# Two-layer hybrid backbone: attention, recurrent branches and feed-forward with adaptive conditioning

A Trainium2 kernel in Tile, and a series of changes to it. Each change is traced through the code, then its result is given.

The kernel runs `DEPTH = 2` layers over 768 tokens, 256 of context and 512 latent, held feature-major in four `xr` tiles. Apart from the conditioning weights `wada`, weights arrive by DMA through `wload`, which splits each into a high and a low F32R part, and three matmuls per product accumulate in PSUM. Attention is emitted unit by unit with `attend_s` and `attend_v`, while a `Stream` generator places projection granules between the units. SBUF tiles share slots by tag (`k3` 16, `ta` 5, `tf` 3, `k4` 4, and one per `k6` role), and PSUM has two slots each for `bulk`, `mx` and the two-bank `s2`. The scheduler derives the semaphores from each tile's accesses, and it hands a slot to the next tile of the tag once all accesses of the earlier one are done.

## The inputs

The reference program's inputs, by name, type and shape:

~~~text
x: float32 [1, 512, 1024]
c: float32 [1, 1024]
ctx: float32 [1, 256, 1024]
c_ctx: float32 [1024]
w_ada: float32 [2, 1024, 6144]
b_ada: float32 [2, 6144]
g_norm1: float32 [2, 1024]
g_norm2: float32 [2, 1024]
w_in: float32 [2, 1024, 3096]
sink_a: float32 [2, 4]
g_q_b: float32 [2, 64]
g_k_b: float32 [2, 64]
b_igate: float32 [2, 2, 4]
b_fgate: float32 [2, 2, 4]
g_mlstm: float32 [2, 256]
conv_w: float32 [2, 3, 768]
conv_b: float32 [2, 768]
a_log: float32 [2, 2, 4]
dt_bias: float32 [2, 2, 4]
d_skip: float32 [2, 4]
g_ssm: float32 [2, 256]
w_out: float32 [2, 1024, 1024]
w_ff1: float32 [2, 1024, 4096]
w_ff2: float32 [2, 4096, 1024]
g_final: float32 [1024]
~~~

## The kernel

This version passes the check below. Parts that the changes do not touch are left out, as marked.

~~~python
from contextlib import ExitStack
import concourse.bass as bass
import concourse.tile as tile
from concourse import mybir
from concourse._compat import with_exitstack
F32 = mybir.dt.float32
F32R = mybir.dt.float32r
I32 = mybir.dt.int32
BF16 = mybir.dt.bfloat16
AF = mybir.ActivationFunctionType
ALU = mybir.AluOpType
AX = mybir.AxisListType
PSUM = bass.MemoryType.PSUM
DRAM = bass.MemoryType.DRAM
P = 128
NL = 512
NX = 256
NT = NX + NL
NJ = NT // P
DEPTH = 2
EPS = 1e-6
BIG = 1e30
LN2 = 0.6931471805599453
C_BADA, C_G1, C_G2, C_CW, C_CB, C_GM, C_GS, C_GB, C_GF = 0, 48, 56, 64, 82, 88, 90, 92, 94
NPC = 102
R_SINK, R_GATE, R_ALOG, R_DSK = 0, 4, 28, 36
NPR = 40
K_ID, K_LE, K_GE, K_HI = 0, 128, 256, 384
NCST = 386
G_CQ, G_CK, G_CO, G_DX, G_DB, G_DC, G_CV, G_AQ, G_ABK, G_BQ, G_ABV = range(11)
FILL_D = ((1.0, 0.75, 0.42, 1.0, 4.6), (0.24, 0.75, 1.15, 0.7, 5.2))
FILL_C = ((0.5, 0.75, 1.0, 2.0), (0.57, 0.75, 1.3, 3.2))
FILL_CB = ((2.3, 0.4, 2.0, 4.0, 2.72), (0.67, 0.34, 1.34, 4.0, 0.94))
FILL_A = ((2.94, 4.67), (5.1, 7.62))
ORDERS = ([0, 1, 2, 3, 4, 5], [1, 0, 5, 4, 3, 2])
@with_exitstack
def tile_hybrid_backbone(ctx, tc, xin, cin, wada, wopen, win0, win, wout, wf1, wf2, pcol, prow, cst, rope, out):
    nc = tc.nc
    V, S, G, TE, SY = nc.vector, nc.scalar, nc.gpsimd, nc.tensor, nc.sync
    sb = ctx.enter_context(tc.tile_pool(name="sb", bufs=1))
    ps = ctx.enter_context(tc.tile_pool(name="ps", bufs=1, space=PSUM))
    dr = ctx.enter_context(tc.tile_pool(name="dr", bufs=1, space=DRAM))
    cnt = [0]
    def T(shape, dt=F32, tag=None, bufs=1, name=None):
        cnt[0] += 1
        nm = f"{name or tag}_{cnt[0]}"
        return sb.tile(list(shape), dt, tag=tag or nm, bufs=bufs, name=nm)
    slots = [0]
    def k6(role, shape, dt=F32, name="k6"):
        return T(shape, dt, f"k6_{slots[0][role]}", 1, name)
    def k3(shape, dt=F32R, name="k3"):
        return T(shape, dt, "k3", 16, name)
    def k4(shape, dt=F32, name="k4"):
        return T(shape, dt, "k4", 4, name)
    def ta(shape, dt=F32, name="ta"):
        return T(shape, dt, "ta", 5, name)
    def tf(shape, dt=F32, name="tf"):
        return T(shape, dt, "tf", 3, name)
    def th_(shape, dt=F32, name="th"):
        return T(shape, dt, "th", 4, name)
    def sm(shape, tag, dt=F32, bufs=1):
        return T(shape, dt, "s_" + tag, bufs, tag)
    def pt(shape, tag, bufs):
        cnt[0] += 1
        return ps.tile(list(shape), F32, tag=tag, bufs=bufs, name=f"{tag}_{cnt[0]}")
    def bulk(shape=(P, 512)):
        return pt(shape, "bulk", 2)
    def mx(shape=(P, 512)):
        return pt(shape, "mx", 2)
    def s2():
        return pt((P, 2, 512), "s2", 2)
    def mm(o, l, r, start=True, stop=True):
        return TE.matmul(o, lhsT=l, rhs=r, start=start, stop=stop)
    def act(o, i, f, bias=None, scale=1.0, accum=None):
        kw = {}
        if bias is not None:
            kw["bias"] = bias
        if accum is not None:
            kw["accum_out"] = accum
        return S.activation(o, i, f, scale=scale, **kw)
    def tt(o, a, b, op):
        return V.tensor_tensor(o, a, b, op)
    def ts(o, a, s1, s2_, op0, op1=None):
        if op1 is None:
            return V.tensor_scalar(o, a, s1, None, op0)
        return V.tensor_scalar(o, a, s1, s2_, op0, op1)
    def stt(o, a, s, b, op0, op1):
        return V.scalar_tensor_tensor(o, a, s, b, op0, op1)
    def bc(ap, shape, axis=-1):
        return ap.unsqueeze(len(ap.shape) if axis == -1 else axis).to_broadcast(list(shape))
    cs = T((P, NCST), name="cst")
    cc = sm((P, 8, 2), "cc")
    slots[0] = tuple(range(12))
    xr = [k6(r, (P, 2, NT), name="x") for r in (3, 9, 10, 11)]
    pcs = [T((P, NPC), name="pcol") for _ in range(DEPTH)]
    prs = [T((P, NPR), name="prow") for _ in range(DEPTH)]
    def load_cols(l):
        SY.dma_start(pcs[l], pcol[l])
        SY.dma_start(prs[l], prow[l:l + 1, :].to_broadcast([P, NPR]))
    for q in range(4):
        SY.dma_start(xr[q], xin[:, 2 * q:2 * q + 2, :])
        if q == 0:
            SY.dma_start(cc, cin)
        if q == 1:
            SY.dma_start(cs, cst)
        if q == 2:
            load_cols(0)
    ident = cs[:, K_ID:K_ID + P]
    ones = T((P, 1), name="ones")
    G.memset(ones, 1.0)
    onesb = T((P, 1), BF16, name="onesb")
    G.memset(onesb, 1.0)
    zer = T((P, 1), name="zer")
    G.memset(zer, 0.0)
    idb = T((P, P), BF16, name="idb")
    mkp = T((P, P), BF16, name="mkp")
    mkn = T((P, P), BF16, name="mkn")
    mods = [T((P, 2, 48), name="mod") for _ in range(DEPTH)]
    silw = sm((P, 48), "silw")
    V.memset(silw, 0.0)
    sil = silw[:, 0:16].rearrange("p (k v) -> p k v", v=2)
    sth = tf((P, 8, 2), name="sth")
    act(sth, cc, AF.Tanh, scale=0.5)
    ts(sil, cc, 0.5, None, ALU.mult)
    stt(sil, sth, 1.0, sil, ALU.add, ALU.mult)
    V.tensor_copy(idb, ident)
    ts(mkp, cs[:, K_LE:K_LE + P], BIG, -BIG, ALU.mult, ALU.add)
    ts(mkn, cs[:, K_GE:K_GE + P], BIG, -BIG, ALU.mult, ALU.add)
    last_dma = [None]
    def wload(srcs):
        res = []
        for src in srcs:
            _, nk, n = src.shape
            per = 4 if n <= P else 2
            step = per if n <= 256 else 1
            for k in range(0, nk, per):
                h = T((P, per, n), F32R, "wh", 6)
                lo = T((P, per, n), F32R, "wl", 6)
                for q in range(0, per, step):
                    raw = T((P, step, n), F32, "wraw", 4)
                    last_dma[0] = SY.dma_start(raw, src[:, k + q:k + q + step, :]).ins
                    hv, lv = h[:, q:q + step], lo[:, q:q + step]
                    act(hv, raw, AF.Copy)
                    tt(lv, raw, hv.bitcast(F32), ALU.subtract)
                res += [(h[:, q, :], lo[:, q, :]) for q in range(per)]
        return res
    def rsq(out_, src, scale, eps):
        n = src.shape[1]
        v = sm((P, 24), "rv")[:, 0:n]
        y = sm((P, 24), "ry")[:, 0:n]
        w = sm((P, 24), "rw")[:, 0:n]
        ts(v, src, scale, eps, ALU.mult, ALU.add)
        ts(y.bitcast(I32), v.bitcast(I32), -0.5, float(0x5F3759DF), ALU.mult, ALU.add)
        tt(w, y, y, ALU.mult)
        tt(w, w, v, ALU.mult)
        stt(w, w, -10.0 / 3.0, w, ALU.add, ALU.mult)
        stt(y, w, 5.0, y, ALU.add, ALU.mult)
        tt(w, y, y, ALU.mult)
        stt(w, w, -0.5 * 0.375 ** 3, v, ALU.mult, ALU.mult)
        stt(out_, w, 1.5 * 0.375, y, ALU.add, ALU.mult)
    LAT = slice(NX, NT)
    CTX = slice(0, NX)
    MAPS = (tuple(range(12)), (7, 1, 5, 3, 9, 2, 6, 10, 8, 4, 0, 11))
    XOUT_ROLES = (3, 4, 0, 11)
    slots[0] = MAPS[0]
    raw_roles = [0, 1, 2, 4, 5, 6, 7, 8]
    def ada_rows(o, k, w):
        for g in range(4):
            i, m = g % 2, g // 2
            mm(o[32 * g:32 * g + 32, :], silw[:, 2 * (k + i):2 * (k + i) + 32], w[:, i, m * P:(m + 1) * P], k == 0, k == 6)
    def ada_cols(l, cb, row, oc):
        TE.transpose(oc, row, ident)
        r = sm((P, 2, 2), "adr", bufs=2)
        V.tensor_reduce(r, oc.rearrange("p (m g i v) -> p v m g i", m=2, g=2, v=2)[:, :, :, :, 0], AX.X, ALU.add)
        tt(mods[l][:, :, 2 * cb:2 * cb + 2], r,
           pcs[l][:, C_BADA + 2 * cb:C_BADA + 2 * cb + 2].unsqueeze(1).to_broadcast([P, 2, 2]), ALU.add)
    def ada_first(i, cb):
        pt_ = mx((P, 256))
        o, oc = pt_[:, 0:P], pt_[:, P:256]
        for kh in range(2):
            raw = k6(raw_roles[(2 * i + kh) % 8], (P, 4, 256), name="adaw")
            SY.dma_start(raw, wada[0, cb, kh])
            for k in range(0, 4, 2):
                ada_rows(o, 4 * kh + k, raw[:, k:k + 2, :])
        row = T((P, P), F32, "adrow", 2)
        act(row, o, AF.Copy)
        ada_cols(0, cb, row, oc)
    ada0 = {"i": 8, "raws": None, "pend": None}
    def ada0_load():
        cb = ada0["i"]
        if cb < 24 and ada0["raws"] is None:
            ada0["raws"] = [T((P, 2, 256), F32, "ada", 4) for _ in range(4)]
            for q in range(4):
                SY.dma_start(ada0["raws"][q], wada[0, cb, q // 2][:, 2 * (q % 2):2 * (q % 2) + 2, :])
    def ada0_finish():
        if ada0["pend"] is not None:
            cb, row = ada0["pend"]
            ada_cols(0, cb, row, bulk((P, P)))
            ada0["pend"] = None
    def ada0_step():
        ada0_finish()
        cb = ada0["i"]
        if cb >= 24:
            return
        o = bulk((P, P))
        for q in range(4):
            ada_rows(o, 2 * q, ada0["raws"][q])
        row = T((P, P), F32, "adrow", 2)
        act(row, o, AF.Copy)
        ada0.update(i=cb + 1, raws=None, pend=(cb, row))
    ada_state = {"i": 0, "pend": None}
    def ada_finish():
        if ada_state["pend"] is None:
            return
        cb, parts = ada_state["pend"]
# ... lines 216 to 218 left out
        for v in range(nv):
            for m in range(2):
                for t, part in enumerate(parts[v]):
                    mm(ap_[:, v, m:m + 1], part[:, m * P:(m + 1) * P], ones if nv == 2 else onesb, t == 0, t == len(parts[v]) - 1)
        for v in range(nv):
            tt(mods[1][:, v, 2 * cb:2 * cb + 2], ap_[:, v, :], pcs[1][:, C_BADA + 2 * cb:C_BADA + 2 * cb + 2], ALU.add)
    def ada_step():
        ada_finish()
# ... lines 227 to 230 left out
        with tc.high_priority(offset=-1000000):
            acc = k4((P, nv, 2, 256), name="acc")
            for q in range(4):
                w = ta((P, 2, 256), name="adar")
                SY.dma_start(w, wada[1, cb, q // 2][:, 2 * (q % 2):2 * (q % 2) + 2, :])
                for v in range(nv):
                    dst = acc[:, v] if q == 0 else ta((P, 2, 256), name="adap")
                    for r in range(2):
                        act(dst[:, r, :], w[:, r, :], AF.Copy, scale=sil[:, 2 * q + r, v:v + 1])
# ... lines 240 to 253 left out
    def feat(W, m, acts, sl, tile=bulk):
        o = tile((P, sl.stop - sl.start))
        ms = slice(m * P, (m + 1) * P)
        n = len(W)
        for k in range(n):
            h, lo = W[k]
            ah, al = acts[k]
            mm(o, h[:, ms], ah[:, sl], k == 0, False)
            mm(o, h[:, ms], al[:, sl], False, False)
            mm(o, lo[:, ms], ah[:, sl], False, k == n - 1)
        return o
    def tok_group(W, j, acts, n):
# ... lines 266 to 273 left out
        return o
    def split_act(src, h, lo, sl):
        act(h[:, sl], src, AF.Copy)
        tt(lo[:, sl], src, h[:, sl].bitcast(F32), ALU.subtract)
    class Rms:
        def __init__(self, n, group=8, eng=V, tile=tf, late=False):
            self.n, self.nj, self.i, self.group, self.eng, self.tile, self.late = n, n // P, 0, group, eng, tile, late
            self.col, self.parts = None, []
        def add(self, x):
            q = self.tile((P, self.n), name="sq")
# ... lines 284 to 293 left out
        def sums(self):
            for part in self.parts:
                first, last = self.col is None, self.i == 8 and part is self.parts[-1]
                if first:
                    self.col = mx((P, self.nj))
                for i in range(self.nj):
                    mm(self.col[:, i:i + 1], part[:, i * P:(i + 1) * P], ones, first and i == 0, last and i == self.nj - 1)
            self.parts = []
        def row(self):
            self.sums()
            r = sm((P, 4), "rc", bufs=2)[:, 0:self.nj]
            rsq(r, self.col, 1.0 / 1024.0, EPS)
            row = mx((P, self.n))
            for i in range(self.nj):
                mm(row[:, i * P:(i + 1) * P], r[:, i:i + 1].to_broadcast([P, P]), ident)
            return row
    def norm_scale(l, v, g0, sc0, cs_=slice(0, 8)):
        s = sm((P, 8), "sc", bufs=4)
        stt(s[:, cs_], mods[l][:, v, sc0 + cs_.start:sc0 + cs_.stop], 1.0, pcs[l][:, g0 + cs_.start:g0 + cs_.stop], ALU.add, ALU.mult)
        return s
    def norm_chunk(xv, sl, s, sh, row, h, lo, pool=False):
        t = ta((P, sl.stop - sl.start), name="xn")
        stt(t, xv, s, row, ALU.mult, ALU.mult)
        if pool:
            act(t, t, AF.Identity, bias=sh)
            act(h[:, sl], t, AF.Copy)
            G.tensor_tensor(lo[:, sl], t, h[:, sl].bitcast(F32), ALU.subtract)
            return
        act(h[:, sl], t, AF.Identity, bias=sh)
        stt(lo[:, sl], t, sh, h[:, sl].bitcast(F32), ALU.add, ALU.subtract)
    class Stream:
        def __init__(self):
            self.gen, self.credit, self.total = None, 0.0, 0.0
        def start(self, granules, total):
            assert self.gen is None
            self.gen, self.credit, self.total, self.gate = self._run(granules), 0.0, total, None
        def _run(self, granules):
            nxt = granules[0][0]()
            for i, (_, groups, *gate) in enumerate(granules):
                W = nxt
# ... lines 334 to 337 left out
                for g in groups:
                    yield from g(W)
        def fill(self, t):
            self.credit += t
            self.total -= t
            while self.credit > 0 and self.gen is not None:
                if self.gate is not None and not self.gate():
                    return
                self.gate = None
                try:
                    r = next(self.gen)
                except StopIteration:
                    self.gen = None
                    break
                if callable(r):
                    self.gate = r
                else:
                    self.credit -= r
            if self.gen is None:
                self.credit = 0.0
        def flush(self):
            self.fill(1e9)
            assert self.gen is None
# ... lines 361 to 397 left out
    def g_do(f, t=0.05):
        def run(W):
            f()
            yield t
        return run
    xspill = dr.tile([P, 8, NL], F32, name="xspill")
    def new_h():
        return [(k3((P, NT), name="h"), k3((P, NT), name="hl")) for _ in range(8)]
    def norm1(st, sl, v):
        row = st.row()
        s = norm_scale(1, v, C_G1, 8)
        for c in range(8):
            norm_chunk(xr[c // 2][:, c % 2, sl], sl, s[:, c:c + 1], mods[1][:, v, c:c + 1], row, *hs[c], pool=c % 2 == 0)
    def norm_out(st, sl, last):
        row = st.row()
        r = T((P, 2, 256), F32, "ada", 4, "fr")[:, 0, :]
        act(r, row, AF.Copy)
        for q in range(4):
            t = ta((P, 2, 256), name="fin")
            for m in range(2):
                if last and (q, m) not in ((1, 1), (2, 1), (3, 1)):
                    tt(t[:, m, :], xr[q][:, m, sl], row, ALU.mult)
                else:
                    G.tensor_tensor(t[:, m, :], xr[q][:, m, sl], r, ALU.mult)
            SY.dma_start(out[:, 2 * q:2 * q + 2, sl.start - NX:sl.stop - NX], t)
    nst = {}
    for l in range(DEPTH):
        slots[0] = MAPS[l]
        need = l < DEPTH - 1
        pc_, pr_, md = pcs[l], prs[l], mods[l]
        first_tok = [2, 3, 4, 5, 0, 1]
        out_tok = first_tok if need else list(range(2, 6))
        segs_out = [LAT, CTX] if need else [LAT]
        def snake(segs):
            return [(0, sl) for sl in segs] + [(1, sl) for sl in segs[::-1]]
        if l == 0:
            ssq = mx()
            ssr = ta((P, NL), name="ssr")
            G.memset(ssr[64:P, NX:NL], 0.0)
            for q in range(4):
                sq = [k3((P, NT), F32, name="sq") for _ in range(2)]
                for i in range(2):
                    act(sq[i], xr[q][:, i, :], AF.Square)
                for i in range(2):
                    for g, sl in ((i, LAT), (2 + i, CTX)):
                        mm(ssq[32 * g:32 * g + 32, 0:sl.stop - sl.start], ones.to_broadcast([P, 32]), sq[i][:, sl], q == 0, q == 3)
            act(ssr[0:64], ssq[0:64], AF.Copy)
            act(ssr[64:P, 0:NX], ssq[64:P, 0:NX], AF.Copy)
            sst = mx()
            for b in range(4):
                TE.transpose(sst[:, b * P:(b + 1) * P], ssr[:, b * P:(b + 1) * P], ident)
            rj = sm((P, 2, 4), "rj")
            V.tensor_reduce(rj, sst.rearrange("p (b s i w) -> p s b i w", b=4, s=2, i=2)[:, :, :, :, 0], AX.X, ALU.add)
            rjf = rj.rearrange("p s b -> p (s b)")[:, 0:6]
            rsq(rjf, rjf, 1.0 / 1024.0, EPS)
            prow_ = s2()
            for j in range(NJ):
                mm(prow_[:, j // 4, (j % 4) * P:(j % 4 + 1) * P], rjf[:, j:j + 1].to_broadcast([P, P]), ident)
            rowx = k4((P, NT), name="rowx")
            rows = [rowx[:, LAT], rowx[:, CTX]]
            act(rows[0], prow_[:, 0, :], AF.Copy)
            act(rows[1], prow_[:, 1, 0:NX], AF.Copy)
            hs = new_h()
            pav, pf = [s2(), bulk()], [s2(), bulk()]
            def cond(q):
                for i in range(2):
                    ada_first(2 * q + i, (4 + q, q)[i])
            cond(0)
            load_cols(1)
            def stage(q, sl):
                i = 0 if sl is LAT else 1
                s = norm_scale(l, i, C_G1, 8, slice(2 * q, 2 * q + 2))
                for c in (2 * q, 2 * q + 1):
                    norm_chunk(xr[c // 2][:, c % 2, sl], sl, s[:, c:c + 1], md[:, i, c:c + 1], rows[i], *hs[c], pool=c % 2 == 1)
            for q in range(4):
                for sl in (LAT, CTX):
                    stage(q, sl)
                W = wload([wopen[i, q] for i in range(2)])
                WT, WF = W[:2], W[2:]
                if q < 3:
                    cond(q + 1)
                else:
                    ada0_load()
                for k in (2 * q, 2 * q + 1):
                    ah, al = hs[k]
                    h, lo = WT[k % 2]
                    for j in first_tok:
                        o = pav[0][:, (j - 2) // 2, 256 * (j % 2):256 * (j % 2) + 256] if j >= 2 else pav[1][:, 256 * j:256 * j + 256]
                        js = slice(j * P, (j + 1) * P)
                        mm(o, ah[:, js], h, k == 0 and j % 2 == 0, False)
                        mm(o, ah[:, js], lo, False, False)
                        mm(o, al[:, js], h, False, k == 7 and j % 2 == 1)
                    h, lo = WF[k % 2]
                    for m in range(2):
                        ms = slice(m * P, (m + 1) * P)
                        parts = [(pf[0][:, m, :], LAT, k == 0, k == 7),
                                 (pf[1][:, 256 * m:256 * m + 256], CTX, k == 0 and m == 0, k == 7 and m == 1)]
                        for o, sl, first, _ in parts:
                            mm(o, h[:, ms], ah[:, sl], first, False)
                            mm(o, h[:, ms], al[:, sl], False, False)
                        for o, sl, _, last in parts:
                            mm(o, lo[:, ms], ah[:, sl], False, last)
        def granule(g, m=None):
            ms = slice(0, 256) if m is None else slice(m * P, (m + 1) * P)
            return wload([win[l, g, kh][:, :, ms] for kh in range(2)])
        def rotate(pp, g, a, rp):
            qs = tf((P, NL), name="qs")
            for b in range(4):
                o_ = slice(32 * b, 32 * b + 32)
                i_ = slice(32 * (b ^ 1), 32 * (b ^ 1) + 32)
                act(qs[o_], pp[i_], AF.Copy, scale=1.0 if g is None else g[i_])
            G.tensor_tensor(qs, qs, rp[:, 1, :], ALU.mult)
            if g is None:
                tt(a, pp, rp[:, 0, :], ALU.mult)
            else:
                stt(a, pp, g, rp[:, 0, :], ALU.mult, ALU.mult)
            G.tensor_tensor(a, a, qs, ALU.add)
            return a
        def put_q(src, eo, sl):
            E, O = eo[0][:, sl], eo[1][:, sl]
            act(E[0:64], src[0:64], AF.Copy)
            act(O[64:128], src[64:128], AF.Copy)
            tt(E[64:128], src[0:64], E[0:64].bitcast(F32), ALU.subtract)
            tt(O[0:64], src[64:128], O[64:128].bitcast(F32), ALU.subtract)
        def put_k(src, khl_, sl):
            for b in range(2):
                own = slice(64 * b, 64 * b + 64)
                oth = slice(64 - 64 * b, 128 - 64 * b)
                H, L = khl_[b][:, 0, sl], khl_[b][:, 1, sl]
                act(H[own], src[own], AF.Copy)
                tt(L[own], src[own], H[own].bitcast(F32), ALU.subtract)
                V.tensor_copy(H[oth], H[own].bitcast(F32))
                act(L[oth], L[own].bitcast(F32), AF.Copy)
        def load_rope():
            rp = k4((P, 2, NL), name="rope")
            SY.dma_start(rp, rope)
            return rp
        eos, khl = {}, {}
        nsk = sm((P, 4), "nsk")
        ts(nsk, pr_[:, R_SINK:R_SINK + 4], -1.0, None, ALU.mult)
        gb = pc_[:, C_GB:C_GB + 2]
        rq = sm((P, NJ, 4), "rq")
        def attend_s(a, kv, j):
            eo, KH = eos[a, kv], khl[a][kv]
            js = slice(j * P, (j + 1) * P)
            if j < 2:
# ... lines 544 to 546 left out
            else:
                band = [b for b in (j - 1, j, j + 1) if 2 <= b < NJ]
            nk = NX + P * len(band)
            blocks = [0, 1] + band
            b0 = band[0] * P if band else NX
            half = nk // 2 if nk > 512 else nk
            nb = nk // half
# ... lines 554 to 557 left out
            for e in range(2):
                sp = s2()
                q = eo[e][:, js]
                for b in range(nb):
                    segs = []
                    lo_, hi_ = b * half, (b + 1) * half
                    if lo_ < NX:
                        segs.append((0, lo_, min(hi_, NX) - lo_))
                    if hi_ > NX:
                        s0 = max(lo_, NX)
                        segs.append((s0 - lo_, b0 + s0 - NX, hi_ - s0))
                    if len(segs) == 2 and segs[1][1] == segs[0][1] + segs[0][2]:
                        segs = [(0, segs[0][1], segs[0][2] + segs[1][2])]
                    mms = []
                    for part in range(2):
                        for o_, s_, n_ in segs:
                            mms.append((sp[:, b, o_:o_ + n_], q, KH[:, part, s_:s_ + n_]))
                    if a == "A":
                        for i, bl in enumerate(blocks):
                            if bl >= 2 and bl != j:
                                mk = mkp if bl < j else mkn
                                k0, k1 = i * P, (i + 1) * P
                                s0, s1 = max(k0, lo_), min(k1, hi_)
                                if s0 < s1:
                                    mms.append((sp[:, b, s0 - lo_:s1 - lo_], idb, mk[:, s0 - k0:s1 - k0]))
                    for i, (o_, l_, r_) in enumerate(mms):
                        mm(o_, l_, r_, i == 0, i == len(mms) - 1)
                sv = sp[:, 0:nb, 0:half]
                me, de = m1[:, e:e + 1], den[:, e:e + 1]
                hd = 2 * kv + e
                V.tensor_reduce(me, sv, AX.XY, ALU.max)
                if a == "A":
                    ts(me, me, -0.125, nsk[:, hd:hd + 1], ALU.mult, ALU.min)
                    act(es[:, e:e + 1], nsk[:, hd:hd + 1], AF.Exp, bias=me, scale=-1.0)
                    scale = 0.125
                else:
                    scale = rq[:, j, hd:hd + 1]
                    stt(me, me, -1.0, scale, ALU.mult, ALU.mult)
                pr = k4((P, nk), name="pr")
                act(pr.rearrange("p (b n) -> p b n", b=nb), sv, AF.Exp, bias=me, scale=scale, accum=de)
                Ps.append(pr)
            if a == "A":
                tt(den, den, es, ALU.add)
            V.reciprocal(den, den)
            R = th_((P, P), name="R")
            V.tensor_copy(R.rearrange("p (e v) -> p e v", e=2), bc(den, (P, 2, 64)))
            return a, kv, j, blocks, Ps, R
        def attend_v(st, yt, mid, f):
            a, kv, j, blocks, Ps, R = st
            js = slice(j * P, (j + 1) * P)
            pv = mx((P, 512))
            nblk = len(blocks)
            def pv_round(i0, n2, pth, ptl):
                for i in range(n2):
                    bl = blocks[i0 + i]
                    mm(pv[:, 0:256], VS[a][:, kv, bl, :], pth[:, i, :], i0 + i == 0, False)
                    mm(pv[:, 0:256], VS[a][:, kv, bl, :], ptl[:, i, :], False, i0 + i == nblk - 1)
            prev = None
            for i0 in range(0, nblk, 2):
                n2 = min(2, nblk - i0)
                tp = mx((P, n2, 2, P))
                for i in range(n2):
                    for e in range(2):
                        TE.transpose(tp[:, i, e, :], Ps[e][:, (i0 + i) * P:(i0 + i + 1) * P], ident)
                ptl = ta((P, n2, 256), F32R, name="ptl")
                pth = ta((P, n2, 256), F32R, name="pth")
                tpf = tp.rearrange("p i e q -> p i (e q)")
                act(pth, tpf, AF.Copy)
                tt(ptl, tpf, pth.bitcast(F32), ALU.subtract)
                if i0 == 0:
                    mid()
                fill(f)
                if prev is not None:
                    pv_round(*prev)
                prev = (i0, n2, pth, ptl)
            fill(f)
            pv_round(*prev)
            TE.transpose(pv[:, 256:384], R, ident)
            tm = th_((P, P), name="tm")
            act(tm[0:64], pv[64:128, 0:P], AF.Copy)
            act(tm[64:128], pv[0:64, P:256], AF.Copy)
            tt(tm[0:64], pv[0:64, 0:P], tm[0:64], ALU.add)
            tt(tm[64:128], pv[64:128, P:256], tm[64:128], ALU.add)
            tt(yt[:, js], pv[:, 256:384], tm, ALU.mult)
        def attention(a, y, units, first, last, done=None, head=None):
            nf = sum(2 if j < 2 else (4 if a == "B" else 3) for _, j in units) + len(units)
            f = (stream.total - first - last) / nf
            cur = [head or attend_s(a, *units[0])]
            fill(first)
            for i, (kv, j) in enumerate(units):
                st = cur[0]
                def mid():
                    if i + 1 < len(units):
                        cur[0] = attend_s(a, *units[i + 1])
                attend_v(st, y[:, kv, :], mid, f)
                fill(f)
                if done is not None:
                    done(kv, j)
        rp = load_rope()
        VS = {a: k6(r, (P, 2, NJ, P), F32R, name="VS") for a, r in (("A", 4), ("B", 5))}
        khl["A"] = [k6(r, (P, 2, NT), F32R, name="KHL") for r in (6, 7)]
        for m in range(2):
            eo_ = k6((8, 0)[m], (P, 2, NT), F32R, name="EO")
            eos["A", m] = eo_[:, 0], eo_[:, 1]
        def q_a(m, sl, pp):
            put_q(rotate(pp, None, tf((P, NL), name="ra"), rp) if sl is LAT else pp, eos["A", m], sl)
        def v_ab(o, j0, n):
            ov = o.rearrange("p (j a b v) -> p a b j v", a=2, b=2, v=64)
            for ai, a in enumerate("AB"):
                act(VS[a][:, :, j0:j0 + n, 0:64], ov[:, ai], AF.Copy)
                tt(VS[a][:, :, j0:j0 + n, 64:128], ov[:, ai], VS[a][:, :, j0:j0 + n, 0:64].bitcast(F32), ALU.subtract)
        if l == 0:
            xr = None
            W = wload([win[l, G_AQ, kh][:, :, P:256] for kh in range(2)])
            v_ab(pav[1], 0, 2)
            put_k(pf[1][:, 0:256], khl["A"], CTX)
            q_a(0, CTX, pf[1][:, 256:512])
            put_k(rotate(pf[0][:, 0, :], None, tf((P, NL), name="ra"), rp), khl["A"], LAT)
            q_a(0, LAT, pf[0][:, 1, :])
            for i in range(2):
                v_ab(pav[0][:, i, :], 2 + 2 * i, 2)
            for sl in segs_out:
                q_a(1, sl, feat(W, 0, hs, sl, mx))
            ada0_step()
        else:
            W = granule(G_ABV)
            WK = granule(G_ABK, 0)
            pav = s2()
            for k in range(8):
                ah, al = hs[k]
                h, lo = W[k]
                for j in range(2, NJ):
                    o = pav[:, (j - 2) // 2, 256 * (j % 2):256 * (j % 2) + 256]
                    js = slice(j * P, (j + 1) * P)
                    mm(o, ah[:, js], h, k == 0 and j % 2 == 0, False)
                    mm(o, ah[:, js], lo, False, False)
                    mm(o, al[:, js], h, False, k == 7 and j % 2 == 1)
            norm1(nst[0], CTX, 1)
            for q in range(4):
                SY.dma_start(xspill[:, 2 * q:2 * q + 2, :], xr[q][:, :, LAT])
            xr = None
            put_k(rotate(feat(WK, 0, hs, LAT), None, tf((P, NL), name="ra"), rp), khl["A"], LAT)
            for i in range(2):
                v_ab(pav[:, i, :], 2 + 2 * i, 2)
            for j in range(2):
                v_ab(tok_group(W, j, hs, 256), j, 1)
            put_k(feat(WK, 0, hs, CTX), khl["A"], CTX)
            W = granule(G_AQ)
            for m in range(2):
                q_a(m, LAT, feat(W, m, hs, LAT))
        GT = sm((P, NJ, 24), "GT")
        E4 = sm((P, 4, NJ, 8), "E4")
# ... lines 710 to 715 left out
        drows = dr.tile([P, P], F32, name="drows", tag="drows", bufs=2)
        drv = drows.rearrange("(q r) t -> q (r t)", r=32)
        dt = u
        def gates():
            X = th_((P, NJ, 16), name="X")
            ts(u[:, :, 0:8], GT[:, :, 8:16], -1.0, None, ALU.mult)
            V.tensor_copy(u[:, :, 8:16], GT[:, :, 16:24])
            ez = tf((P, 3, NJ, 16), name="ez")
            e, z, q_ = ez[:, 0], ez[:, 1], ez[:, 2]
            stt(e, u, -1.0, u, ALU.mult, ALU.max)
            act(e, e, AF.Exp, scale=-1.0)
            ts(z, e, 2.0, None, ALU.add)
            V.reciprocal(z, z)
            tt(e, e, z, ALU.mult)
            tt(z, e, e, ALU.mult)
            ts(q_, z, 1.0 / 17.0, None, ALU.mult)
            for k in (15, 13, 11, 9, 7, 5, 3):
                stt(q_, q_, 1.0 / k, z, ALU.add, ALU.mult)
            stt(q_, q_, 1.0, e, ALU.add, ALU.mult)
            ts(u, u, 0.0, None, ALU.max)
# ... lines 736 to 756 left out
            R = th_((P, P), name="R")
# ... lines 758 to 764 left out
            RS = th_((P, P), name="RS")
# ... lines 766 to 772 left out
            ME = sm((P, NJ, 8), "ME")
# ... lines 774 to 785 left out
            MR = th_((P, 64), name="MR")
# ... lines 787 to 838 left out
            def run(o):
                if zs_[0] is None:
                    zs_[0] = k6(1, (P, NJ, 256), name="zs")
                tt(GT[:, j, :], o[:, 0:24], pr_[:, R_GATE:R_GATE + 24], ALU.add)
                if j in out_tok:
                    th = tf((P, 256), name="thz")
                    act(th, o[:, 24:280], AF.Tanh, scale=0.5)
                    stt(zs_[0][:, j, :], th, 1.0, o[:, 24:280], ALU.add, ALU.mult)
# ... lines 847 to 877 left out
        def ev_v(j):
            def run(o):
                if "v1" not in kv_t:
                    kv_t["v1"] = k6(0, (P, NJ, 4, 65), name="v1")
                    G.memset(kv_t["v1"][:, :, :, 64:65], 1.0)
                act(kv_t["v1"][:, j, :, 0:64], o.rearrange("p (h v) -> p h v", v=64), AF.Copy)
            return run
        def ev_c(name, role, m, sl, scale):
            def run(o):
                if name not in kv_t:
                    kv_t[name] = k6(role, (P, 2, NT), name=name)
                act(kv_t[name][:, m, sl], o, AF.Copy, scale=scale)
            return run
# ... lines 891 to 928 left out
        def d_raw(j):
            js = slice(j * P, (j + 1) * P)
            raw = mx((P, 2, P))
            for g in range(2):
                mm(raw[:, g, :], fB[:, g, js], fC[:, g, js])
            return raw
        raws = [d_raw(out_tok[0])]
        for ji, j in enumerate(out_tok):
            js = slice(j * P, (j + 1) * P)
            raw = raws[ji]
            CB = k4((P, 2, 4, P), name="CB")
# ... lines 940 to 946 left out
            W_ = ta((P, 4, P), name="W")
# ... lines 948 to 989 left out
        def ev_o(j):
            return lambda o: act(tho[:, j, :], o, AF.Tanh, scale=0.5)
        def norm_b(dst, sl, g, sqs):
            def run(pp):
                sq = tf((P, sl.stop - sl.start), name="bsq")
                act(sq, pp, AF.Square)
                if sl is LAT:
                    rotate(pp, g, dst, rp)
                else:
                    act(dst, pp, AF.Copy, scale=g)
                sqs.append(sq)
            return run
        kcs = {n: sm((P, NJ, 2), "kc" + n) for n in ("k", "q0", "q1")}
        def col_b(n, sl, sqs):
            def run():
                sq = sqs.pop(0)
                nj, j0 = (sl.stop - sl.start) // P, sl.start // P
                kc = bulk((P, nj, 2))
                for i in range(nj):
                    mm(kc[:, i, :], sq[:, i * P:(i + 1) * P], cs[:, K_HI:K_HI + 2])
                V.tensor_copy(kcs[n][:, j0:j0 + nj, :], kc)
            return run
        def rsq_b(n, j0=0):
            def run():
                v = kcs[n][:, j0:NJ, :].rearrange("p j h -> p (j h)")
                rsq(v, v, 1.0 / 64.0, EPS)
                if n != "k":
                    m = int(n[1])
                    ts(rq[:, j0:NJ, 2 * m:2 * m + 2], kcs[n][:, j0:NJ, :], 0.125, None, ALU.mult)
            return run
        def apply_k(sl):
            def run():
                n = sl.stop - sl.start
                nj, j0 = n // P, sl.start // P
                R = tf((P, nj, P), name="kR")
# ... lines 1025 to 1035 left out
        def later(*fs):
            return g_do(lambda: mids.append(lambda: [f() for f in fs]), 0.4 * len(fs))
        gs = [g_feat(0, hs, sl, norm_b(kB[:, sl], sl, gb[:, 1:2], sqk)) for sl in (LAT, CTX)]
        grs.append((lambda: granule(G_ABK, 1), spread(gs, 1)))
        def gq(m, sl):
            return g_feat(m, hs, sl, norm_b(qB[:, m, sl], sl, gb[:, 0:1], sqq))
        def cq(m):
            return later(*[col_b(f"q{m}", sl, sqq) for sl in segs_q], rsq_b(f"q{m}", jq))
# ... lines 1044 to 1059 left out
        SC = k6(10, (P, 2, NJ, 2, 65), name="SC")
# ... lines 1061 to 1083 left out
        def c_raw(j):
            js = slice(j * P, (j + 1) * P)
            raw = s2()
            for q in range(2):
                for e in range(2):
                    er = slice(64 * e, 64 * e + 64)
                    mm(raw[:, e, q * P:(q + 1) * P], kT[er, q, js], qT[er, q, js])
            return raw
        asl = slice(0 if need else NX, NT)
        HALVES = [slice(NX, NX + 256), slice(NX + 256, NT)]
        ys = [None] * 8
        def split_y(i, src):
            hh, ll = k3((P, NT), name="yh"), k3((P, NT), name="yl")
            split_act(src[:, asl], hh, ll, asl)
            ys[i] = (hh, ll)
        xr = []
        def load_x():
            q = len(xr)
            xr.append(k6(XOUT_ROLES[q], (P, 2, NT), name="x"))
            if l == 0:
                SY.dma_start(xr[q], xin[:, 2 * q:2 * q + 2, :])
            else:
                SY.dma_start(xr[q][:, :, LAT], xspill[:, 2 * q:2 * q + 2, :])
        def add_res(pp, sl, c, gi):
            xv = xr[c // 2][:, c % 2, sl]
            stt(xv, pp, md[:, 0 if sl.start >= NX else 1, gi + c:gi + c + 1], xv, ALU.mult, ALU.add)
        def ev_res(sl, c, gi):
            return lambda o: add_res(o, sl, c, gi)
        NE = NX + 2
# ... lines 1113 to 1132 left out
        def load_b(cb):
            W = wload([wout[l, cb, 1][:, 2:4]])
            late.append((W, cb))
            return W
        def g_last(m, i, cb):
            def evac(o):
                add_res(o, fsegs[i][0], 2 * cb + m, 16)
                x_chunk(i, 2 * cb + m)
            return lambda W: g_feat(m, [(yS[k][:, 0, :], yS[k][:, 1, :]) for k in range(2)], fsegs[i][0], evac)(W)
# ... lines 1142 to 1157 left out
        def c_norm(js_):
            t4 = slice(4 * js_[0], 4 * js_[-1] + 4)
            rsq(ssC[:, t4], ssC[:, t4], 1.0 / 64.0, EPS)
# ... lines 1161 to 1169 left out
        for ji, j in enumerate(out_tok):
# ... lines 1171 to 1177 left out
            MB = k4((P, 2, 4, P), name="MB")
# ... lines 1179 to 1249 left out
        def split_b(m, sl):
            if m not in yS:
                yS[m] = k6((7, 1)[m], (P, 2, NT), F32R, name="yS")
            split_act(yB[:, m, sl], yS[m][:, 0, :], yS[m][:, 1, :], sl)
        def done_b(kv, j):
            if j % 2 == 1:
                split_b(kv, slice((j - 1) * P, (j + 1) * P))
            if kv == 1 and j == (5 if need else 3):
                ready.add("B")
# ... lines 1259 to 1265 left out
        def put_row(i):
            sl = fsegs[i][0]
            row = rms[i].row()
            if need or i == 0:
                rowt.append(tf((P, sl.stop - sl.start if need else NL), name="row"))
            act(rowt[-1] if need else rowt[0][:, i * 256:i * 256 + 256], row, AF.Copy)
# ... lines 1272 to 1278 left out
        AT_ROLES = ((9, 2, 6, 10), (8, 7, 1, 5))
        psegs = [(0, slice(NE, NE + NL)), (1, slice(0, NE))] if need else [(0, slice(0, NE)), (1, slice(NE, NE + 256))]
        def whole():
            for c in range(8):
                t = T((P, NL), F32, "ada", 4, "xn") if c % 2 == 0 else ta((P, NL), name="xn")
                nrm.append(t)
                G.tensor_tensor(t, xr[c // 2][:, c % 2, LAT], rowt[0], ALU.mult)
                act(t, t, AF.Identity, scale=sc2[0][:, c:c + 1], bias=md[:, 0, 24 + c:25 + c])
                put_whole(c, 1)
        def put_whole(c, i):
            dst = slice(NE + 256 * i, NE + 256 * i + 256)
            split_act(nrm[c][:, 256 * i:256 * i + 256], h2[c][0][:, dst], h2[c][1][:, dst], slice(0, 256))
        nrm = []
        def ffn1(b):
# ... lines 1293 to 1295 left out
            for cb in range(2):
                W = wload([wf1[l, 2 * b + cb, kh] for kh in range(2)])
# ... lines 1298 to 1342 left out
        def ahead():
            nonlocal hs
            if l == 0:
                hs = new_h()
                norm1(nst[LAT.start], LAT, 0)
            else:
                norm_out(nst[HALVES[0].start], HALVES[0], False)
        def ffn2(b, at):
# ... lines 1351 to 1373 left out
            for cb in range(4):
                W = wload([wf2[l, b, cb]])
# ... lines 1376 to 1402 left out
_INS = ["xin", "cin", "wada", "wopen", "win0", "win", "wout", "wf1", "wf2", "pcol", "prow", "cst", "rope"]
_OUTS = [((128, 8, 512), "float32")]
def _arrange(inputs):
# ... lines 1406 to 1408 left out
    def feat(t):
        return t.T.reshape(8, 128, -1).transpose(1, 0, 2)
    r["xin"] = np.concatenate([feat(a["ctx"][0]), feat(a["x"][0])], axis=2)
    r["cin"] = np.stack([a["c"][0].reshape(8, 128).T, a["c_ctx"].reshape(8, 128).T], axis=2)
    def blocks(w, n):
        d, k, m = w.shape
        return w.reshape(d, k // 512, 4, 128, m // n, n).transpose(0, 4, 1, 3, 2, 5)
# ... lines 1416 to 1422 left out
    def heads(start, n):
        return np.concatenate([start + 64 * h + perm for h in range(n)])
    def run(start, n):
        return np.arange(start, start + n)
    def hd(start):
        return [start + d * 4 + h for h in range(4) for d in range(2)]
# ... lines 1429 to 1444 left out
    def cols(v):
        return v.reshape(-1, 128).T
    pc, pr = [], []
    for l in range(depth):
        gb = [np.tile(a[n][l][p], 2)[:, None] for n in ("g_q_b", "g_k_b") for p in (perm,)]
# ... lines 1450 to 1471 left out
def kernel(**inputs):
# ... lines 1473 to 1478 left out
    for name in _INS:
        v = laid[name]
        arrays[f"in_{name}_dram"] = v
        args.append(nc.dram_tensor(f"in_{name}_dram", v.shape, mybir.dt.from_np(v.dtype), kind="ExternalInput").ap())
    for i, (shape, dtype) in enumerate(_OUTS):
        args.append(nc.dram_tensor(f"out_{i}_dram", shape, mybir.dt.from_np(_np.dtype(dtype)), kind="ExternalOutput").ap())
# ... lines 1485 to 1490 left out
~~~

## The check

Each version is built for the chip and then run in the instruction-level simulator with its race detector on. The run must end, and the outputs must be finite and agree with the reference within bounds. A version can fail by a data race (a PSUM bank conflict among them), a semaphore race, a deadlock, NaN or inf, wrong values, a read of memory that it has not written, or a refusal by the build. The simulator fills memory that was never written with NaN and refuses most reads of bytes that still belong to an earlier tile. Tile gives a tile its slot at its first write; tiles of one tag take their slots in the order in which the code first writes them, while other ready work may be reordered; a deadlock over slots is found when the kernel is built.

## Change 1, to the kernel above

~~~diff
--- before.py
+++ after.py
@@ -94,17 +94,14 @@
     xr = [k6(r, (P, 2, NT), name="x") for r in (3, 9, 10, 11)]
     pcs = [T((P, NPC), name="pcol") for _ in range(DEPTH)]
     prs = [T((P, NPR), name="prow") for _ in range(DEPTH)]
-    def load_cols(l):
-        SY.dma_start(pcs[l], pcol[l])
+    def load_row(l):
         SY.dma_start(prs[l], prow[l:l + 1, :].to_broadcast([P, NPR]))
     for q in range(4):
         SY.dma_start(xr[q], xin[:, 2 * q:2 * q + 2, :])
         if q == 0:
             SY.dma_start(cc, cin)
-        if q == 1:
-            SY.dma_start(cs, cst)
-        if q == 2:
-            load_cols(0)
+    SY.dma_start(cs, cst)
+    SY.dma_start(pcs[0], pcol[0])
     ident = cs[:, K_ID:K_ID + P]
     ones = T((P, 1), name="ones")
     G.memset(ones, 1.0)
@@ -174,7 +171,13 @@
         V.tensor_reduce(r, oc.rearrange("p (m g i v) -> p v m g i", m=2, g=2, v=2)[:, :, :, :, 0], AX.X, ALU.add)
         tt(mods[l][:, :, 2 * cb:2 * cb + 2], r,
            pcs[l][:, C_BADA + 2 * cb:C_BADA + 2 * cb + 2].unsqueeze(1).to_broadcast([P, 2, 2]), ALU.add)
-    def ada_first(i, cb):
+    def ada_load(i, cb):
+        raws = []
+        for kh in range(2):
+            raws.append(k6(raw_roles[(2 * i + kh) % 8], (P, 4, 256), name="adaw"))
+            SY.dma_start(raws[kh], wada[0, cb, kh])
+        return raws
+    def ada_first(raws, cb):
         pt_ = mx((P, 256))
         o, oc = pt_[:, 0:P], pt_[:, P:256]
         for kh in range(2):
@@ -431,6 +434,7 @@
         def snake(segs):
             return [(0, sl) for sl in segs] + [(1, sl) for sl in segs[::-1]]
         if l == 0:
+            raws0 = [ada_load(i, (4, 0)[i]) for i in range(2)]
             ssq = mx()
             ssr = ta((P, NL), name="ssr")
             G.memset(ssr[64:P, NX:NL], 0.0)
@@ -455,24 +459,29 @@
                 mm(prow_[:, j // 4, (j % 4) * P:(j % 4 + 1) * P], rjf[:, j:j + 1].to_broadcast([P, P]), ident)
             rowx = k4((P, NT), name="rowx")
             rows = [rowx[:, LAT], rowx[:, CTX]]
-            act(rows[0], prow_[:, 0, :], AF.Copy)
-            act(rows[1], prow_[:, 1, 0:NX], AF.Copy)
+            prows = [prow_[:, 0, :], prow_[:, 1, 0:NX]]
             hs = new_h()
             pav, pf = [s2(), bulk()], [s2(), bulk()]
-            def cond(q):
+            def cond(q, raws=None):
                 for i in range(2):
-                    ada_first(2 * q + i, (4 + q, q)[i])
-            cond(0)
-            load_cols(1)
+                    cb = (4 + q, q)[i]
+                    ada_first(raws[i] if raws else ada_load(2 * q + i, cb), cb)
+            cond(0, raws0)
+            W0 = wload([wopen[i, 0] for i in range(2)])
+            for l_ in range(DEPTH):
+                load_row(l_)
+            SY.dma_start(pcs[1], pcol[1])
             def stage(q, sl):
                 i = 0 if sl is LAT else 1
                 s = norm_scale(l, i, C_G1, 8, slice(2 * q, 2 * q + 2))
                 for c in (2 * q, 2 * q + 1):
-                    norm_chunk(xr[c // 2][:, c % 2, sl], sl, s[:, c:c + 1], md[:, i, c:c + 1], rows[i], *hs[c], pool=c % 2 == 1)
+                    norm_chunk(xr[c // 2][:, c % 2, sl], sl, s[:, c:c + 1], md[:, i, c:c + 1], (rows if q else prows)[i], *hs[c], pool=c % 2 == 1)
+                if q == 0:
+                    act(rows[i], prows[i], AF.Copy)
             for q in range(4):
                 for sl in (LAT, CTX):
                     stage(q, sl)
-                W = wload([wopen[i, q] for i in range(2)])
+                W = wload([wopen[i, q] for i in range(2)]) if q else W0
                 WT, WF = W[:2], W[2:]
                 if q < 3:
                     cond(q + 1)
~~~

The change reorders the opening DMAs, adds `ada_load`, hands its tiles to `ada_first` as `raws`, loads `W0` early, and lets the first `stage` read `prows` from PSUM. Two things are to be checked: whether the `i` read inside `ada_first` gives `raw` a role whose slot is free, and whether `prow_` leaves its `s2` slot before `pf[0]` needs it.

`ada_first(raws, cb)` binds no `i`, so it reads the `i` of `tile_hybrid_backbone`, left at 1 by the loops over `sq`; `cond`, `stage` and the comprehensions bind their own. Every call therefore puts `raw` on `raw_roles[2]` and `raw_roles[3]`, roles 2 and 4. `xr` sits on 3, 9, 10 and 11. The `ada_load` tiles are never read, so one on role 2 or 4 is released when its own DMA ends, and a `raw` when its `ada_rows` end. The slot is freed each time by earlier code, and the fresh DMA brings `wada[0, cb, kh]` for the right `cb`.

`s2` has two slots, first written by `prow_`, `pav[0]`, `pf[0]` in that order. All readers of `prow_` are in `stage(0, LAT)` and `stage(0, CTX)`, emitted before the first matmul into `pav[0]`. They need `xr`, `hs` and the `mods` columns from `cond(0)`, nothing from `pav` or `pf`, so `prow_` leaves. `stt(t, xv, s, row, ...)` has one PSUM tensor input, the most that "PSUM — Partial Sum Buffer" in the Trainium skill allows VectorE.

Verdict: it passes the check.

Result: the version passed the check.

## Change 2, on top of change 1

~~~diff
--- before.py
+++ after.py
@@ -435,28 +435,22 @@
             return [(0, sl) for sl in segs] + [(1, sl) for sl in segs[::-1]]
         if l == 0:
             raws0 = [ada_load(i, (4, 0)[i]) for i in range(2)]
-            ssq = mx()
-            ssr = ta((P, NL), name="ssr")
-            G.memset(ssr[64:P, NX:NL], 0.0)
+            W0 = wload([wopen[i, 0] for i in range(2)])
+            col = mx((P, NJ))
             for q in range(4):
                 sq = [k3((P, NT), F32, name="sq") for _ in range(2)]
                 for i in range(2):
                     act(sq[i], xr[q][:, i, :], AF.Square)
-                for i in range(2):
-                    for g, sl in ((i, LAT), (2 + i, CTX)):
-                        mm(ssq[32 * g:32 * g + 32, 0:sl.stop - sl.start], ones.to_broadcast([P, 32]), sq[i][:, sl], q == 0, q == 3)
-            act(ssr[0:64], ssq[0:64], AF.Copy)
-            act(ssr[64:P, 0:NX], ssq[64:P, 0:NX], AF.Copy)
-            sst = mx()
-            for b in range(4):
-                TE.transpose(sst[:, b * P:(b + 1) * P], ssr[:, b * P:(b + 1) * P], ident)
-            rj = sm((P, 2, 4), "rj")
-            V.tensor_reduce(rj, sst.rearrange("p (b s i w) -> p s b i w", b=4, s=2, i=2)[:, :, :, :, 0], AX.X, ALU.add)
-            rjf = rj.rearrange("p s b -> p (s b)")[:, 0:6]
-            rsq(rjf, rjf, 1.0 / 1024.0, EPS)
+                for sl in (LAT, CTX):
+                    tt(sq[0][:, sl], sq[0][:, sl], sq[1][:, sl], ALU.add)
+                    for j in range(sl.start // P, sl.stop // P):
+                        mm(col[:, j:j + 1], sq[0][:, j * P:(j + 1) * P], ones, q == 0 and j == 2, q == 3 and j == 1)
+            rj = sm((P, NJ), "rj")
+            rsq(rj, col, 1.0 / 1024.0, EPS)
             prow_ = s2()
-            for j in range(NJ):
-                mm(prow_[:, j // 4, (j % 4) * P:(j % 4 + 1) * P], rjf[:, j:j + 1].to_broadcast([P, P]), ident)
+            for j in first_tok:
+                i = (j - 2) % NJ
+                mm(prow_[:, i // 4, (i % 4) * P:(i % 4 + 1) * P], rj[:, j:j + 1].to_broadcast([P, P]), ident)
             rowx = k4((P, NT), name="rowx")
             rows = [rowx[:, LAT], rowx[:, CTX]]
             prows = [prow_[:, 0, :], prow_[:, 1, 0:NX]]
@@ -467,7 +461,6 @@
                     cb = (4 + q, q)[i]
                     ada_first(raws[i] if raws else ada_load(2 * q + i, cb), cb)
             cond(0, raws0)
-            W0 = wload([wopen[i, 0] for i in range(2)])
             for l_ in range(DEPTH):
                 load_row(l_)
             SY.dma_start(pcs[1], pcol[1])
~~~

The change moves `W0` ahead of the statistics and replaces the `ssq`, `ssr` and `sst` path with squares summed in pairs and accumulated per token block into `col`. Two things are to be checked: whether one start flag at `j == 2` leaves every column of `col` accumulating correctly, and whether `prow_`, filled in `first_tok` order, matches the slices in `prows`.

`col` is an `mx` tile with a PSUM bank to itself, and each matmul writes one column on all 128 partitions. At `q == 0` the order is `j` = 2, 3, 4, 5, then 0, 1. The start flag at `j == 2` clears the written-bits of the whole bank over all four quadrants, as "PSUM — Partial Sum Buffer" in the Trainium skill states. The other five columns then find clear bits and overwrite; the trips `q` = 1 to 3 find set bits and add. No other start touches that bank meanwhile, so all six columns hold four summands, each a sum of two squared chunks.

`first_tok` is 2, 3, 4, 5, 0, 1, and `i = (j - 2) % NJ` maps it to 0 to 5. Blocks 2 to 5 fill `prow_[:, 0, :]`, and blocks 0 and 1 fill `prow_[:, 1, 0:256]`. That is LAT then CTX, as `prows` lists them.

That loop also leaves the outer `i`, which `ada_first` reads, at 5. `(2 * 5 + kh) % 8` is 2 and 3, so `raw` takes roles 2 and 4, where each earlier tile has its last access in code already emitted.

Verdict: it passes the check.

Result: the version passed the check.

## Change 3, on top of change 2

~~~diff
--- before.py
+++ after.py
@@ -181,10 +181,8 @@
         pt_ = mx((P, 256))
         o, oc = pt_[:, 0:P], pt_[:, P:256]
         for kh in range(2):
-            raw = k6(raw_roles[(2 * i + kh) % 8], (P, 4, 256), name="adaw")
-            SY.dma_start(raw, wada[0, cb, kh])
             for k in range(0, 4, 2):
-                ada_rows(o, 4 * kh + k, raw[:, k:k + 2, :])
+                ada_rows(o, 4 * kh + k, raws[kh][:, k:k + 2, :])
         row = T((P, P), F32, "adrow", 2)
         act(row, o, AF.Copy)
         ada_cols(0, cb, row, oc)
@@ -437,6 +435,7 @@
             raws0 = [ada_load(i, (4, 0)[i]) for i in range(2)]
             W0 = wload([wopen[i, 0] for i in range(2)])
             col = mx((P, NJ))
+            junk = s2()
             for q in range(4):
                 sq = [k3((P, NT), F32, name="sq") for _ in range(2)]
                 for i in range(2):
@@ -445,6 +444,8 @@
                     tt(sq[0][:, sl], sq[0][:, sl], sq[1][:, sl], ALU.add)
                     for j in range(sl.start // P, sl.stop // P):
                         mm(col[:, j:j + 1], sq[0][:, j * P:(j + 1) * P], ones, q == 0 and j == 2, q == 3 and j == 1)
+                for i in range(4):
+                    mm(junk[:, i % 2, :], onesb.to_broadcast([P, P]), sq[1].bitcast(BF16)[:, 0:NL])
             rj = sm((P, NJ), "rj")
             rsq(rj, col, 1.0 / 1024.0, EPS)
             prow_ = s2()
~~~

The change makes `ada_first` use the `raws` passed to it, and adds matmuls of `onesb` with `sq[1]` viewed as BF16 into a PSUM tile `junk`. Two things are to be checked: whether any bit pattern in that BF16 view can be multiplied without affecting the run or outputs, and whether `junk`, never read, frees its `s2` slot for `pav[0]` and `pf[0]`.

`sq[1]` is an F32 tile of squares, [128, 768], written by `act(sq[i], xr[q][:, i, :], AF.Square)`. Viewed as BF16, `[:, 0:NL]` covers 256 floats per partition, each as a high and a low half. The high half of a finite square is finite. The low half is sixteen bare mantissa bits, eight of which now stand as an exponent. Nothing keeps them from being all ones: one exponent pattern in 256, of whose 128 fractions 127 mean NaN. Each trip feeds 128 × 256 = 32,768 such halves to `mm(junk[:, i % 2, :], ...)`, so NaN operands enter the matmul from the `q = 0` trip on. The check rejects that. On a chip no output would change, for nothing reads `junk` and `col` is built from `sq[0]`.

`junk` and `prow_` take the two `s2` slots. `junk`'s last access is the matmul `i = 3` of `q = 3`, after which `pav[0]` can have its slot; `prow_` is last read in `stage(0, CTX)`, ahead of `pf[0]`. This place holds, but the NaN operand in `sq[1]` is met first.

Verdict: it produces NaN or inf.

Result: the version produced NaN or inf.

~~~text
NonfiniteError: sq_34_124 has 121 nan elements, 0.18463134765625%
~~~
